# A change to a kernel

A Trainium2 kernel in raw Bass. Each change is traced through the code before it is run; then its result is given, and at the end why.

## The inputs

From the reference program:

~~~python
D_MODEL = 1024
BATCH = 1
SEQ = 512
DEPTH = 2
WINDOWS = (128, 512, 2048)
DILATIONS = (1, 4, 16)
N_GROUPS = 3
HEADS_PER_GROUP = 8
HEAD_DIM = 128
N_ATTN_HEADS = N_GROUPS * HEADS_PER_GROUP
ATTN_OUT_WIDTH = HEADS_PER_GROUP * HEAD_DIM
QKV_WIDTH = N_GROUPS * 3 * HEADS_PER_GROUP * HEAD_DIM
NUM_BUCKETS = 32
MAX_DISTANCE = 2048
LRU_WIDTH = D_MODEL
LRU_BLOCKS = 4
LRU_BLOCK_WIDTH = LRU_WIDTH // LRU_BLOCKS
LRU_CONV_WIDTH = 4
LRU_C = 8.0
D_FF = 3 * D_MODEL
FFN_CONV_WIDTH = 3
RMS_EPS = 1e-6
NEG_INF = -1e30
N_ATTN_LAYERS = (DEPTH + 1) // 2
N_LRU_LAYERS = DEPTH // 2
CHUNK = 64
Q_BLOCK = 128
N_MEM = 256
EPS = 1e-6
DA_HEADS = 4
DA_DIM = 64
DA_VDIM = 2 * DA_DIM
SB_HEADS = 4
SB_DIM = 64
MLA_HEADS = 4
MLA_NOPE = 64
MLA_ROPE = 32
MLA_V = 64
MLA_Q_RANK = 256
MLA_KV_RANK = 128
ROPE_THETA = 10000.0
MAX_DISTANCE_2 = 128
MEM_HEADS = 4
MEM_DIM = 64
D_FF_2 = 4 * D_MODEL
MIX_WIDTH = DA_HEADS * DA_VDIM + SB_HEADS * SB_DIM + MLA_HEADS * MLA_V
def setup_inputs(seed=0):
    out = dict(first_inputs(seed))
    for name, value in second_inputs(seed + 1).items():
        if name != "x":
            out[name + "_2"] = value
    return out
def setup_inputs(seed=0):
    import zlib
    import numpy as np
    out = dict(_drawn_inputs(seed))
    spreads = {}
    factors = {'lru_ga_b': 8.0,
     'lru_gx_b': 8.0,
     'rel_bias_2': 4.768,
     'mix_norm_g_2': 8.0,
     'da_q_norm_g_2': 8.0,
     'da_k_norm_g_2': 8.0,
     'da_lambda_2': 5.4,
     'da_subln_g_2': 8.0,
     'sb_out_g_2': 8.0,
     'mla_cq_norm_g_2': 8.0,
     'mla_ckv_norm_g_2': 8.0,
     'mla_q_norm_g_2': 8.0,
     'mla_k_norm_g_2': 8.0,
     'mla_out_g_2': 8.0,
     'memx_norm_g_2': 8.0,
     'mem_norm_g_2': 8.0,
     'mem_q_norm_g_2': 8.0,
     'mem_k_norm_g_2': 8.0,
     'ffn_norm_g_2': 6.582}
    for name, (base, spread) in spreads.items():
        noise = np.random.default_rng([zlib.crc32(name.encode()), seed]).standard_normal(out[name].shape)
        drawn = base * np.exp(spread * noise) if base else spread * noise
        out[name] = __import__('jax').numpy.asarray(drawn.astype(out[name].dtype))
    for name, factor in factors.items():
        out[name] = (out[name] * factor).astype(out[name].dtype)
    return out
~~~

## The kernel

This version passes the check below. Parts that the changes do not touch are left out, as marked.

~~~python
from contextlib import ExitStack, contextmanager
import numpy as np
import concourse.bass as bass
from concourse import mybir
F32 = mybir.dt.float32
F32R = mybir.dt.float32r
ACT = mybir.ActivationFunctionType
ALU = mybir.AluOpType
AX_X = mybir.AxisListType.X
P = 128
D = 1024
S = 512
KC = D // P
# ... lines 14 to 26 left out
LRU_ORDER = [(u[0], int(u[1])) for u in "x0 x1 x2 x3 x4 g0 x5 x6 g1 x7 y0 g2 y1 y2 y3 g3 y4 y5 y6 y7".split()]
LRU_OUTS = [u for u in LRU_ORDER if u[0] != "g"]
# ... lines 29 to 41 left out
F1_W = 2 * P - 1
F_W = F0_W + 2 * F1_W
F2_W = S + P - 1
RING_A, RING_B = 3, 4
BANKS_A, BANKS_B = 3, 2
AHEAD = 2
RING_F, AHEAD_F = 6, 5
PARAMS_ACT = 20
TOGETHER = 3
AHEAD_2 = 4
UNITS_ATTN, UNITS_FFN, UNITS_LRU = HEADS * 9 + KC, FF_BLOCKS * 3 * KC, 3 * KC + 4
LRU_FIRST = UNITS_ATTN + UNITS_FFN
SPLIT_RINGS = ((0, (0, 1, 2)), (UNITS_ATTN, (3, 4, 5, 2, 0, 1)), (LRU_FIRST, (3, 4, 5)),
               (LRU_FIRST + TOGETHER, (2, 0, 1)), (LRU_FIRST + len(LRU_ORDER), (1, 2, 0, 3, 4, 5)))
class Counts:
    def __init__(self, eng):
        self.eng = eng
        self.seen = {}
        self.base, self.looped = {}, {}
        self.scratch = [eng.alloc_register(f"wait{n}") for n in range(4)]
        self.turn = self.loops = 0
        self.units = self.outs = 0
        self.ring, self.slots, self.banks = "A", RING_A, BANKS_A
        self.bank_order, self.first_out = tuple(range(BANKS_A)), 0
        self.misc = None
    def __call__(self, name, k=1, lag=0):
        seen = self.seen[name] = self.seen.get(name, 0) + k
# ... lines 69 to 76 left out
    def loop(self, n, names):
# ... lines 78 to 82 left out
        before, looped = dict(self.seen), dict(self.looped)
        units, outs, misc = self.units, self.outs, self.misc
# ... lines 85 to 93 left out
        assert (self.units - units) % self.slots == 0 and (self.outs - outs) % self.banks == 0
        assert (self.units - units) % len(self.split_ring()[1]) == 0
        self.units, self.outs = units + n * (self.units - units), outs + n * (self.outs - outs)
# ... lines 97 to 101 left out
    def slot(self):
        return self.units % self.slots
    def split_ring(self):
        if self.ring == "B":
            return 0, tuple(range(RING_B))
        return [r for r in SPLIT_RINGS if r[0] <= self.units][-1]
    def split_slot(self):
        first, order = self.split_ring()
        return order[(self.units - first) % len(order)]
    def raw(self):
        return f"raw_{self.ring}{self.slot()}"
    def bank(self):
        return self.bank_order[(self.outs - self.first_out) % self.banks]
    def use_banks(self, *order):
        self.bank_order, self.first_out, self.banks = order, self.outs, len(order)
    def second_ring(self):
        self.ring, self.slots, self.banks = "B", RING_B, BANKS_B
        self.bank_order, self.first_out = tuple(range(BANKS_B)), 0
        self.units = self.outs = 0
# ... lines 121 to 196 left out
def build_program(nc, t, out):
    with ExitStack() as ctx:
        names = (
            [f"raw_A{n}" for n in range(RING_A)] + [f"raw_B{n}" for n in range(RING_B)] +
            "hi_split unit_ready ffn_ready acc_full acc_freed misc_act misc_dve "
# ... lines 202 to 204 left out
            "o_hi o_lo conv_begun conv_mid conv_done gelu_done hid32 hid_hi hid_lo "
            "gate_done xb_ready xb_hi xb_lo lam_act lam_dve gate_full r_done a_done w_mid w_done v_done mult_done b_mid scanned hs32 "
# ... lines 207 to 210 left out
        sems = {n: ctx.enter_context(nc.semaphore(n)) for n in names}
        def sb(name, shape, dt=F32, c=ctx):
            return c.enter_context(nc.sbuf_tensor("s_" + name, shape, dt))
        bank = [ctx.enter_context(nc.psum_tensor(f"acc{n}", [P, S], F32)) for n in range(3)]
        wide = [ctx.enter_context(nc.psum_tensor(f"wide{n}", [P, 2 * S], F32)) for n in range(2)]
        misc = ctx.enter_context(nc.psum_tensor("misc", [P, S], F32))
        acc = [*(b[:] for b in bank), wide[0][:, 0:S], wide[0][:, S:], wide[1][:, 0:S], wide[1][:, S:], misc[:]]
# ... lines 218 to 233 left out
        f_dram = nc.dram_tensor("bias_by_distance", [GROUPS * HEADS, F_W], F32, kind="Internal")
        b_dram = nc.dram_tensor("bias_by_head", [HEADS, (P + 1) * F_W], F32, kind="Internal")
        b2_dram = nc.dram_tensor("bias_by_head_2", [2 * HEADS_2, (P + 1) * F2_W], F32, kind="Internal")
# ... lines 237 to 241 left out
        f2_dram = nc.dram_tensor("bias_by_distance_2", [2 * HEADS_2, F2_W], F32, kind="Internal")
        mn_dram = nc.dram_tensor("memory_normed", [P, KC * N_MEM], F32, kind="Internal")
# ... lines 244 to 287 left out
        w_hi_a = w_hi + [sb(f"w_hi_f{n}", [P, KC, P], F32R, stage) for n in range(RING_F - RING_A)]
        w_lo_a = w_lo + [sb(f"w_lo_f{n}", [P, KC, P], F32R, stage) for n in range(RING_F - RING_A)]
# ... lines 290 to 292 left out
        xb_hi = sb("xb_hi", [P, KC, S], F32R, stage)
        xb_lo = sb("xb_lo", [P, KC, S], F32R, stage)
# ... lines 295 to 299 left out
        y2 = sb("y2", [P, KC, S], F32, stage)
# ... lines 301 to 361 left out
        po = bank[2]
# ... lines 363 to 378 left out
        def _(sp):
# ... lines 380 to 459 left out
            def ffn(layer, between=None):
# ... lines 461 to 479 left out
                with count.loop(FF_BLOCKS - 1,
                                "raw_A0 raw_A1 raw_A2 ffn_ready") as b:
# ... lines 482 to 484 left out
            def gate_unit(n):
                if past := count("ffn_ready", lag=3):
                    sp.wait_ge(sems["ffn_ready"], past)
# ... lines 488 to 492 left out
                count.units += 1
            for kind, n in LRU_ORDER:
                if kind == "g":
                    gate_unit(n)
                else:
                    n += KC * (kind == "y")
                    unit(w_in[:, :, n * P:(n + 1) * P], "ffn_ready")
            w_out = chunks(t["lru_w_out"].rearrange("a k n -> (a k) n"))
            for n in range(KC):
                unit(w_out[:, :, n * P:(n + 1) * P], "ffn_ready")
            ffn(1, second_constants)
            sp.wait_ge(sems["ffn_ready"], count("ffn_ready", 0))
# ... lines 505 to 553 left out
        def _(pool):
            count = Counts(pool)
            def unit(w_hi_of, w_lo_of):
                pool.wait_ge(sems["hi_split"], count("hi_split"))
                s, w = count.slot(), count.split_slot()
                pool.tensor_tensor(w_lo_of[w][:], raw[s][:], w_hi_of[w][:].bitcast(F32), ALU.subtract).then_inc(sems["unit_ready"], 1)
                pool.wait_ge(sems["unit_ready"], count("unit_ready"))
                count.units += 1
            with count.loop(UNITS_ATTN // RING_A,
                            "hi_split unit_ready") as i:
                for _ in range(RING_A):
                    unit(w_hi_a, w_lo_a)
            for _ in range(UNITS_ATTN % RING_A):
                unit(w_hi_a, w_lo_a)
            count("hi_split", 2 * UNITS_FFN + UNITS_LRU)
            def unit_by_halves():
                pool.wait_ge(sems["hi_split"], count("hi_split"))
# ... lines 571 to 575 left out
                count.units += 1
            count.second_ring()
            with count.loop((LAYERS * UNITS_LAYER + AHEAD_2) // RING_B,
                            "hi_split unit_ready") as i:
                for _ in range(RING_B):
                    unit_by_halves()
        @block.tensor
        def _(pe):
# ... lines 584 to 593 left out
            def three(out, ahi, alo, bhi, blo, start, stop, sem=None, **kw):
                mm(out, ahi, bhi, start=start, stop=False, **kw)
                mm(out, ahi, blo, start=False, stop=False, **kw)
                if sem:
                    mm(out, alo, bhi, start=False, stop=stop, **kw).then_inc(sems[sem], 1)
                    count(sem)
                else:
                    mm(out, alo, bhi, start=False, stop=stop, **kw)
            def unit(b_hi, b_lo, before=None, ready="unit_ready"):
                pe.wait_ge(sems[ready], count(ready))
                if past := count("acc_freed", lag=count.banks):
                    pe.wait_ge(sems["acc_freed"], past)
                s, o = count.split_slot(), acc[count.bank()]
                for k in range(KC):
                    if before:
                        before(k)
                    three(o, w_hi_a[s][:, k, :], w_lo_a[s][:, k, :], b_hi[:, k, :], b_lo[:, k, :], k == 0, k == KC - 1,
                          "acc_full" if k == KC - 1 else None)
                count.units += 1
                count.outs += 1
# ... lines 614 to 633 left out
            for c in range(KC):
# ... lines 635 to 638 left out
                turn4(bank[c % 2], [x_in[:, j, c * P:(c + 1) * P] for j in range(TT)], "t_done")
            n_dma = sum(copies * (1 + (at % P + rows - 1) // P) for at, rows, _, copies in COLS.values())
# ... lines 641 to 643 left out
            for c in range(COL_TILES):
                if past := count("cols_in", lag=2):
                    pe.wait_ge(sems["cols_in"], past)
                nc.tensor.transpose(bank[c % 2][:, 0:P], rows_in[:, c, :], ident).then_inc(sems["t_done"], 1)
# ... lines 648 to 673 left out
            def scores(c):
# ... lines 675 to 678 left out
                three(o[:, 0:S], q_hi[:, 0, q], q_lo[:, 0, q], k_hi[:, 0, :], k_lo[:, 0, :], True, True)
                for g in (1, 2):
                    three(o[:, S + (g - 1) * P:S + g * P], q_hi[:, g, q], q_lo[:, g, q], k_hi[:, g, q], k_lo[:, g, q],
# ... lines 682 to 685 left out
                    pe.wait_ge(sems["acc_freed"], past)
# ... lines 687 to 692 left out
            def pv():
# ... lines 694 to 696 left out
                for j in range(TT):
                    three(misc[:], v_hi[:, 0, j * P:(j + 1) * P], v_lo[:, 0, j * P:(j + 1) * P], pt_hi[:, j, :], pt_lo[:, j, :],
                          j == 0, False)
                for g in (1, 2):
                    for c in range(TT):
                        q = slice(c * P, (c + 1) * P)
                        three(misc[:, q], v_hi[:, g, q], v_lo[:, g, q], pt_hi[:, TT + g - 1, q], pt_lo[:, TT + g - 1, q],
# ... lines 704 to 711 left out
            def first_pair():
                slots, banks = [], []
                for n in range(2):
                    count("acc_freed")
                    slots.append(count.split_slot())
                    banks.append(acc[count.bank()])
                    count.units += 1
                    count.outs += 1
                for step in range(KC + 2):
                    if step < KC:
                        pe.wait_ge(sems["h_lo"], count("h_lo"))
                    for n, k in enumerate((step, step - 2)):
                        if 0 <= k < KC:
                            if k == 0:
                                pe.wait_ge(sems["unit_ready"], count("unit_ready"))
                            three(banks[n], w_hi_a[slots[n]][:, k, :], w_lo_a[slots[n]][:, k, :], h_hi[:, k, :], h_lo[:, k, :],
                                  k == 0, k == KC - 1, "acc_full" if k == KC - 1 else None)
# ... lines 729 to 759 left out
            with count.loop(HEADS - 1,
                            "acc_freed acc_full lo_ready misc_dve p_ready pv_full unit_ready v_turned wide_freed wide_full") as i:
# ... lines 762 to 764 left out
            for n in range(KC):
                unit(h_hi, h_lo, (lambda k: pe.wait_ge(sems["o_lo"], count("o_lo"))) if n == 0 else None)
# ... lines 767 to 774 left out
            def together(b_hi, b_lo, chunk):
                slots, banks = [], []
                for n in range(TOGETHER):
                    pe.wait_ge(sems["ffn_ready"], count("ffn_ready"))
                    pe.wait_ge(sems["acc_freed"], count("acc_freed", lag=count.banks))
                    slots.append(count.split_slot())
                    banks.append(acc[count.bank()])
                    count.units += 1
                    count.outs += 1
                for k in range(KC):
                    pe.wait_ge(sems[chunk], count(chunk))
                    for n in range(TOGETHER):
                        three(banks[n], w_hi_a[slots[n]][:, k, :], w_lo_a[slots[n]][:, k, :], b_hi[:, k, :], b_lo[:, k, :],
                              k == 0, k == KC - 1, "acc_full" if k == KC - 1 else None)
            def chunks_first(b_hi, b_lo, chunk):
                slots, banks = [], []
                for n in range(TOGETHER):
                    pe.wait_ge(sems["ffn_ready"], count("ffn_ready"))
                    pe.wait_ge(sems["acc_freed"], count("acc_freed", lag=count.banks))
                    slots.append(count.split_slot())
                    banks.append(acc[count.bank()])
                    for k in range(KC - 1):
                        if n == 0:
                            pe.wait_ge(sems[chunk], count(chunk))
                        three(banks[n], w_hi_a[slots[n]][:, k, :], w_lo_a[slots[n]][:, k, :], b_hi[:, k, :], b_lo[:, k, :],
                              k == 0, False)
                    count.units += 1
                    count.outs += 1
                pe.wait_ge(sems[chunk], count(chunk))
# ... lines 804 to 809 stand in the diff
                        unit(h_hi, h_lo, ready="ffn_ready")
                    chunks_first(hid_hi, hid_lo, "hid_lo")
                    for n in range(TOGETHER, KC):
                        unit(hid_hi, hid_lo, ready="ffn_ready")
                ff_block(0, TOGETHER)
                with count.loop(FF_BLOCKS - 1,
                                "acc_freed acc_full hid_lo ffn_ready") as b:
                    ff_block(b)
            output_stats(3 * KC - 1)
            count.use_banks(*banks_ffn)
            together(h_hi, h_lo, "h_lo")
# ... lines 821 to 823 left out
            def gates(n):
                pe.wait_ge(sems["xb_lo"], count("xb_lo", 2))
                pe.wait_ge(sems["ffn_ready"], count("ffn_ready"))
                w_hi_g, w_lo_g = (w[count.split_slot()][:].rearrange("p k n -> p (k n)") for w in (w_hi_a, w_lo_a))
                if n == 0:
                    take_misc(None)
                for g in range(4):
                    if n:
                        pe.wait_ge(sems["r_done"], 4 * (n - 1) + g + 1)
                    o = acc[banks_gates[g]]
                    for k in range(2):
                        c = 2 * P * (2 * (g // 2) + k) + P * (g % 2)
                        three(o, w_hi_g[:, c:c + P], w_lo_g[:, c:c + P], xb_hi[:, 2 * n + k, :], xb_lo[:, 2 * n + k, :],
                              k == 0, k == 1, "gate_full" if k else None)
                count.units += 1
            count.use_banks(*banks_lru)
            together(h_hi, h_lo, "h_lo")
            stats()
            for kind, n in LRU_ORDER[TOGETHER:]:
                if kind == "g":
# ... lines 844 to 850 stand in the diff
            count.use_banks(*banks_ffn2)
            together(h_hi, h_lo, "h_lo")
            stats()
            ffn()
            output_stats(2 * KC - 1)
            def layer(i):
                half = lambda m: slice(SUB * m, SUB * (m + 1))
                def product(o, terms, sem="acc_full"):
                    for n, (a, a2, b, b2) in enumerate(terms):
                        three(o, a, a2, b, b2, n == 0, n == len(terms) - 1, sem if n == len(terms) - 1 else None)
                def unit_of(rhs_hi, rhs_lo, n=S, before=None):
                    pe.wait_ge(sems["unit_ready"], count("unit_ready"))
                    if past := count("acc_freed", lag=count.banks):
                        pe.wait_ge(sems["acc_freed"], past)
                    s, o = count.slot(), bank[count.bank()]
                    for k in range(KC):
                        if before:
                            before(k)
                        three(o[:, 0:n], w_hi_b[s][:, k, :], w_lo_b[s][:, k, :], rhs_hi[:, k, :], rhs_lo[:, k, :],
                              k == 0, k == KC - 1, "acc_full" if k == KC - 1 else None)
                    count.units += 1
                    count.outs += 1
# ... lines 873 to 890 left out
                        pe.wait_ge(sems["acc_freed"], past)
                    turn4(misc, [vt2[:, j * P:(j + 1) * P] for j in range(TT)], "v_turned")
                def weigh_values(later=0):
# ... lines 894 to 898 left out
                    for j in range(TT):
                        q = slice(j * P, S)
                        three(po[:, q], vh[:, j, :], vl[:, j, :], ah[:, j, q], al[:, j, q], j == 0, j == TT - 1,
# ... lines 902 to 948 left out
                def first_units():
                    slots, banks = [], []
                    for n in range(3):
                        pe.wait_ge(sems["unit_ready"], count("unit_ready"))
                        if n < 2:
                            pe.wait_ge(sems["acc_freed"], count("acc_freed", lag=count.banks))
# ... lines 955 to 957 left out
                        slots.append(count.slot())
                        banks.append(bank[count.bank()] if n < 2 else po)
                        count.units += 1
                        count.outs += 1
                    for k in range(KC):
                        pe.wait_ge(sems["h_lo"], count("h_lo"))
                        for n in range(3):
                            three(banks[n][:], w_hi_b[slots[n]][:, k, :], w_lo_b[slots[n]][:, k, :], h_hi[:, k, :], h_lo[:, k, :],
                                  k == 0, k == KC - 1, "acc_full" if k == KC - 1 else None)
# ... lines 967 to 1057 left out
                def mla_values():
                    for j in range(TT):
                        r = slice(j * P, (j + 1) * P)
                        three(next_wide()[:, 0:HEADS_2 * SUB].rearrange("p (h c) -> p h c", h=HEADS_2), ckh[:, r], ckl[:, r],
                              values_of(w_hi_b), values_of(w_lo_b), True, True, "wide_full")
                def mla_products(h):
                    if past := count("acc_freed", lag=count.banks):
                        pe.wait_ge(sems["acc_freed"], past)
                    product(bank[count.bank()][0:MLA_W, :],
# ... lines 1067 to 1069 left out
                    count.outs += 1
                    if past := count("acc_freed", lag=count.banks):
                        pe.wait_ge(sems["acc_freed"], past)
                    product(bank[count.bank()][0:SUB, :], [(flat(w_hi_b, sv)[:, h * P:h * P + SUB],
                                                           flat(w_lo_b, sv)[:, h * P:h * P + SUB], ckh[:], ckl[:])])
                    count.outs += 1
                def mla_sums():
                    head_sum(ONES, MLA_W, squared="mla_sq")
                    pe.wait_ge(sems["mla_sq"], count("mla_sq"))
                    if past := count("acc_freed", lag=count.banks):
                        pe.wait_ge(sems["acc_freed"], past)
                    mm(bank[count.bank()][0:MLA_W, :], square[0:MLA_W, ONES, 0:MLA_W], sq[0:MLA_W, 1, :], start=True,
                       stop=True).then_inc(sems["acc_full"], 1)
                    count("acc_full")
                    count.outs += 1
                    if past := count("acc_freed", lag=count.banks):
                        pe.wait_ge(sems["acc_freed"], past)
                    o = bank[count.bank()][0:MLA_W, :]
                    mm(o, square[0:MLA_W, IDENT, 0:MLA_W], sd[0:MLA_W, 1, 0:S], start=True, stop=False)
                    mm(o, square[0:MLA_W, TURN, 0:MLA_W], vt2[0:MLA_W, :], start=False, stop=True).then_inc(sems["acc_full"], 1)
                    count("acc_full")
                    count.outs += 1
# ... lines 1092 to 1106 left out
                def mla_weigh(h, lag):
# ... lines 1108 to 1112 left out
                    for j in range(TT):
                        q = slice(j * P, S)
                        three(po[:, q], mla_vh[:, j, c], mla_vl[:, j, c], ah[:, j, q], al[:, j, q], j == 0, j == TT - 1,
# ... lines 1116 to 1135 left out
                count.units += 2
                def out_chunk(s, o, k):
                    three(o[:], w_hi_b[s][:, k, :], w_lo_b[s][:, k, :], ys_hi[:, k, :], ys_lo[:, k, :],
                          k == 0, k == KC - 1, "acc_full" if k == KC - 1 else None)
                pair = []
                for n in range(2):
                    pe.wait_ge(sems["unit_ready"], count("unit_ready"))
                    if past := count("acc_freed", lag=count.banks):
                        pe.wait_ge(sems["acc_freed"], past)
                    pair.append((count.slot(), bank[count.bank()]))
                    count.units += 1
                    count.outs += 1
                    for k in range(KC - 1):
                        if n == 0 and k == 3:
                            mla_weigh(HEADS_2 - 1, 0)
                        if n == 0:
                            pe.wait_ge(sems["o_lo"], count("o_lo"))
# ... lines 1153 to 1155 left out
                pe.wait_ge(sems["o_lo"], count("o_lo"))
# ... lines 1157 to 1166 left out
                def mem_scores(h):
                    m, c = half(h % 2), h // 2
                    for q in range(TT):
                        r = slice(q * P, (q + 1) * P)
                        three(next_wide()[:, 0:N_MEM], mq_hi[m, c, r], mq_lo[m, c, r], mk_hi[m, c, :], mk_lo[m, c, :],
                              True, True, "wide_full")
                mem_scores(0)
                for h in range(HEADS_2):
# ... lines 1175 to 1182 left out
                    for j in range(2):
                        c = slice(h // 2 * P, (h // 2 + 1) * P)
                        three(po[:], mv_hi[:, j, c], mv_lo[:, j, c], pm_hi[:, j, :], pm_lo[:, j, :], j == 0, j == 1,
                              "po_full" if j == 1 else None)
                pe.wait_ge(sems["o_lo"], count("o_lo", 2))
                for u in range(2):
                    pe.wait_ge(sems["unit_ready"], count("unit_ready"))
                    s = count.slot()
                    for n in range(4):
                        if past := count("acc_freed", lag=count.banks):
                            pe.wait_ge(sems["acc_freed"], past)
                        product(bank[count.bank()][:], [(flat(w_hi_b, s)[:, k * S + n * P:k * S + (n + 1) * P],
                                                      flat(w_lo_b, s)[:, k * S + n * P:k * S + (n + 1) * P],
                                                      om_hi[:, k, :], om_lo[:, k, :]) for k in range(2)])
                        count.outs += 1
                    count.units += 1
# ... lines 1199 to 1206 left out
                with count.loop(D_FF_2 // D - 1,
                                "acc_freed acc_full hid_lo unit_ready") as b:
# ... lines 1209 to 1211 left out
            with count.loop(LAYERS,
                            "mla_sq acc_freed acc_full h_lo hid_lo hn_lo hn_sq m_lo misc_act misc_dve kr_in o_lo "
# ... lines 1214 to 1217 left out
                pe.wait_ge(sems["acc_freed"], past)
# ... lines 1219 to 1224 left out
        def _(act):
# ... lines 1226 to 1228 left out
            def split(loads=1):
                if past := count("acc_full", 0):
                    act.wait_ge(sems["acc_full"], past)
                s, w = count.slot(), count.split_slot()
                act.wait_ge(sems[count.raw()], count(count.raw(), 16 * loads))
                dst, src = (w_hi_a[w], raw[s]) if count.ring == "A" else (w_hi_b[w], raw_b[s])
                fn(dst[:], src[:], ACT.Copy).then_inc(sems["hi_split"], 1)
                act.wait_ge(sems["hi_split"], count("hi_split"))
                count.units += 1
            def output(more=True):
                if more:
                    split()
                act.wait_ge(sems["acc_full"], count("acc_full"))
                count("acc_freed")
                count.outs += 1
            def freed():
                if past := count("acc_freed", 0):
                    act.wait_ge(sems["acc_freed"], past)
# ... lines 1247 to 1273 left out
            for _ in range(AHEAD):
# ... lines 1275 to 1362 left out
            with count.loop(HEADS - 2,
                            "acc_freed acc_full bias_in bias_spread exp_done hi_ready hi_split nmax_ready pt_hi raw_A0 raw_A1 raw_A2 "
# ... lines 1365 to 1373 left out
            def project(y, splits):
                for n in range(KC):
                    for _ in range(splits[n] - 1):
                        split()
                    if n == KC - 1:
                        nc.scalar.preload_act_table_set("natural_log_exp_and_others")
                    o = acc[count.bank()]
                    output()
                    if n < KC - 1:
                        freed()
                        square_of(y[:, n, :])
                    else:
                        square_of(o)
                split()
            project(y0, (1, 1, 1, 1, 1, 2, 2, 1))
# ... lines 1389 to 1391 left out
            def ffn(layer):
# ... lines 1393 to 1396 left out
                def ff_block(b, last=False):
# ... lines 1398 to 1413 left out
                    for n in range(KC):
                        if last and layer == 1 and n == KC - AHEAD_2 + 1:
                            count.second_ring()
                        if last and n == KC - 1:
                            nc.scalar.preload_act_table_set("natural_log_exp_and_others")
                        output(not last or layer == 0 or n < KC - AHEAD_F or n > KC - AHEAD_2)
                        if last:
                            freed()
                            square_of(y1[:, n, :])
                    if last and layer == 1:
                        split()
                ff_block(0)
                with count.loop(FF_BLOCKS - 2,
                                "acc_freed acc_full conv_begun conv_done gelu_done hi_split hid32 hid_hi raw_A0 raw_A1 "
                                "raw_A2") as b:
                    ff_block(b + 1)
                ff_block(FF_BLOCKS - 1, last=True)
# ... lines 1431 to 1437 left out
            act.wait_ge(sems["lam_act"], count("lam_act"))
            fn(lamc[:, 0, :], lamc[:, 0, :], ACT.Ln, bias=1.0).then_inc(sems["lam_act"], 1)
            act.wait_ge(sems["lam_act"], count("lam_act"))
            def conv_hi(c):
                act.wait_ge(sems["xb_ready"], count("xb_ready"))
                fn(xb_hi[:, c, :], xb[:, c, :], ACT.Copy).then_inc(sems["xb_hi"], 1)
                act.wait_ge(sems["xb_hi"], count("xb_hi"))
            lam = lambda j: lamc[:, 1, j:j + 1]
            def tiles(n):
                return [(2 * n + d, 2 * (n % 2) + d) for d in range(2)]
            acc_full0, acc_freed0 = count("acc_full", 0), count("acc_freed", 0)
            def split_next():
                u = count.units - LRU_FIRST
                if u > AHEAD_F:
                    kind, n = LRU_ORDER[u - 3]
                    if kind == "g":
                        act.wait_ge(sems["gate_full"], 4 * (n + 1))
                    else:
                        act.wait_ge(sems["acc_full"], acc_full0 + LRU_OUTS.index((kind, n)) + 1)
                split(2 if LRU_ORDER[u:u + 1] and LRU_ORDER[u][0] == "g" else 1)
            def sigmoids(n):
                if n >= 2:
                    act.wait_ge(sems["scanned"], n - 1)
                for g in range(4):
                    j, b = tiles(n)[g % 2]
                    act.wait_ge(sems["gate_full"], count("gate_full"))
                    fn((r4, i4)[g // 2][:, b, :], acc[banks_gates[g]], ACT.Sigmoid,
                       bias=col(("lru_ga_b", "lru_gx_b")[g // 2], j)).then_inc(sems["r_done"], 1)
# ... lines 1466 to 1470 left out
            def decays(n):
# ... lines 1472 to 1475 left out
                for _, b in tiles(n):
                    fn(r4[:, b, :], t4[:, b, :], ACT.Ln, scale=-1.0, bias=1.0).then_inc(sems["w_mid"], 1)
                    act.wait_ge(sems["w_mid"], count("w_mid"))
                for _, b in tiles(n):
                    fn(r4[:, b, :], r4[:, b, :], ACT.Exp, scale=-1.0).then_inc(sems["w_done"], 1)
                    act.wait_ge(sems["w_done"], count("w_done"))
            def roots(n):
                for _, b in tiles(n):
# ... lines 1484 to 1488 left out
                    act.wait_ge(sems["acc_freed"], acc_freed0 + LRU_OUTS.index(("y", j)) + 1)
                    fn(gate[:, j, :], gate[:, j, :], ACT.Gelu_apprx_tanh).then_inc(sems["gate_done"], 1)
                    act.wait_ge(sems["gate_done"], count("gate_done"))
            def gated_hi(js):
                for j in js:
                    act.wait_ge(sems["hs32"], count("hs32"))
                    fn(xb_hi[:, j, :], gate[:, j, :], ACT.Copy).then_inc(sems["o_hi"], 1)
                    act.wait_ge(sems["o_hi"], count("o_hi"))
            conv_hi(0)
            split_next()
            split_next()
            conv_hi(1)
            conv_hi(2)
            split_next()
            act.wait_ge(sems["lam_dve"], count("lam_dve", 2))
            sigmoids(0)
            split_next()
            conv_hi(3)
            split_next()
            tanhs(0)
            decays(0)
            split_next()
            conv_hi(4)
            conv_hi(5)
            split_next()
# ... lines 1514 to 1516 left out
            split_next()
            decays(1)
            split_next()
            roots(0)
            split_next()
            roots(1)
            sigmoids(2)
            split_next()
# ... lines 1525 to 1527 left out
            split_next()
            gelus(range(0, 3))
            split_next()
            split_next()
            gelus([3])
            sigmoids(3)
            split_next()
            tanhs(3)
            roots(2)
            gated_hi(range(0, 2))
            gelus(range(4, 6))
            split_next()
# ... lines 1540 to 1545 stand in the diff
            gated_hi(range(6, 8))
# ... lines 1547 to 1553 stand in the diff
            ffn(1)
            norm_pair(lambda c: col("mix_norm_g_2", c))
            def layer(i):
                def output(more=True, new=True):
                    if new and more:
                        split()
                    act.wait_ge(sems["acc_full"], count("acc_full"))
                    count("acc_freed")
                    count.outs += 1
                    freed()
# ... lines 1564 to 1746 left out
                def squared_output(rows, part, new):
                    if new:
                        split()
                    act.wait_ge(sems["acc_full"], count("acc_full"))
                    o = bank[count.bank()]
                    count("acc_freed")
                    count.outs += 1
# ... lines 1754 to 1758 left out
                def mla_hi(h):
                    head_rstd(MLA_W, MLA_W)
                    rs_k = sd[0:MLA_W, 1, S:2 * S]
                    act.wait_ge(sems["acc_full"], count("acc_full"))
                    fn(rs_k, bank[count.bank()][0:MLA_W, :], ACT.Ln, bias=eps[0:MLA_W, 0:1], scale=1.0 / MLA_W).then_inc(sems["mla_ln"], 1)
                    count("acc_freed")
                    count.outs += 1
# ... lines 1766 to 1771 left out
                    count("acc_full")
                    count("acc_freed")
                    count.outs += 1
# ... lines 1775 to 1855 left out
                def ff_block(b, last=False):
# ... lines 1857 to 1864 left out
                    for n in range(KC):
                        if last:
# ... lines 1867 to 1873 left out
                with count.loop(D_FF_2 // D - 1,
                                "acc_freed acc_full hi_split hid_hi hid_lo raw_B0 raw_B1 raw_B2 raw_B3 sq32") as b:
# ... lines 1876 to 1890 left out
        def _(dve):
# ... lines 1892 to 1894 left out
            def output():
                dve.wait_ge(sems["acc_full"], count("acc_full"))
# ... lines 1897 to 1942 left out
            for c in range(KC):
                dve.wait_ge(sems["t_done"], count("t_done"))
                nc.vector.tensor_copy(x[:, c, :], bank[c % 2][:]).then_inc(sems["x_ready"], 1)
                dve.wait_ge(sems["x_ready"], count("x_ready"))
            for c in range(COL_TILES):
                dve.wait_ge(sems["t_done"], count("t_done"))
                nc.vector.tensor_copy(cols[:, c * P:(c + 1) * P], bank[c % 2][:, 0:P]).then_inc(sems["cols_in"], 1)
# ... lines 1950 to 2033 left out
                        tt(tmp[:, 1, :], o[:], rstd[:], ALU.mult).then_inc(sems["acc_freed"], 1)
                        dve.wait_ge(sems["acc_freed"], count("acc_freed"))
                    else:
                        tt(as_residue(tmp[:, j % 2, :]), by_residue(o[:]), by_residue(rstd[:]), ALU.mult).then_inc(sems["acc_freed"], 1)
                        dve.wait_ge(sems["acc_freed"], count("acc_freed"))
# ... lines 2039 to 2048 left out
                tt(vt[:, 0, :], o[:], rstd[:], ALU.mult).then_inc(sems["acc_freed"], 1)
                dve.wait_ge(sems["acc_freed"], count("acc_freed"))
# ... lines 2051 to 2068 left out
                    tt(as_residue(vt[:, g, :]), by_residue(o[:]), by_residue(rstd[:]), ALU.mult).then_inc(sems["acc_freed"], 1)
                    dve.wait_ge(sems["acc_freed"], count("acc_freed"))
# ... lines 2071 to 2073 left out
            with count.loop(HEADS - 1,
                            "acc_freed acc_full bias_in exp_done hi_ready lo_ready misc_dve nmax_ready p_ready pt_hi "
# ... lines 2076 to 2079 left out
            for c in range(KC):
                dve.wait_ge(sems["o_hi"], count("o_hi"))
                tt(h_lo[:, c, :], attn_o[:, c, :], h_hi[:, c, :].bitcast(F32), ALU.subtract).then_inc(sems["o_lo"], 1)
                count("o_lo")
            def split_lo():
                dve.wait_ge(sems["hi_split"], count("hi_split"))
                s, w = count.slot(), count.split_slot()
                tt(w_lo_a[w][:], raw[s][:], w_hi_a[w][:].bitcast(F32), ALU.subtract).then_inc(sems["ffn_ready"], 1)
                count("ffn_ready")
                count.units += 1
            def project(y, los):
                for n in range(KC):
                    o = output()
                    if n == KC - 1:
                        add_square()
                        split_lo()
                        pe_square()
                        dve.wait_ge(sems["sq_ready"], count("sq_ready", 0))
                    nc.vector.tensor_copy(y[:, n, :], o).then_inc(sems["acc_freed"], 1)
                    dve.wait_ge(sems["acc_freed"], count("acc_freed"))
                    if 0 < n < KC - 1:
                        add_square()
                    for _ in range(los[n]):
                        split_lo()
            count.units += UNITS_ATTN
            count("hi_split", UNITS_ATTN)
            project(y0, (0, 0, 0, 0, 0, 1, 2, 1))
            count.use_banks(*banks_ffn)
            norm_pair(y0, lambda c: col("norm_mix_post", c), lambda c: col("norm_ffn_pre", c))
            def ffn(layer):
# ... lines 2110 to 2116 left out
                def ff_block(b, first=False, last=False):
                    for j in range(KC):
                        for s in range(2):
                            o = output()
                            tt(up[:, s, 2:2 + S], o[:], rstd[:], ALU.mult).then_inc(sems["acc_freed"], 1)
                            dve.wait_ge(sems["acc_freed"], count("acc_freed"))
                            split_lo()
# ... lines 2124 to 2135 left out
                    for n in range(KC):
                        o = output()
                        if first:
                            nc.vector.tensor_copy(y1[:, n, :], o).then_inc(sems["acc_freed"], 1)
                        else:
                            tt(y1[:, n, :], y1[:, n, :], o, ALU.add).then_inc(sems["acc_freed"], 1)
                        count("acc_freed")
                        if last and n:
                            add_square()
                        if not last or layer == 0 or n < KC - AHEAD_F:
                            split_lo()
                    if last:
                        pe_square()
                ff_block(0, first=True)
                with count.loop(FF_BLOCKS - 2,
                                "acc_freed acc_full conv_begun conv_done conv_mid gelu_done hi_split ffn_ready hid32 hid_hi hid_lo") as b:
                    ff_block(b + 1)
                ff_block(FF_BLOCKS - 1, last=True)
# ... lines 2154 to 2161 left out
                tt(xpad[:, 3:3 + S], o[:], rstd[:], ALU.mult).then_inc(sems["acc_freed"], 1)
                dve.wait_ge(sems["acc_freed"], count("acc_freed"))
# ... lines 2164 to 2176 left out
            def conv_lo(c):
                dve.wait_ge(sems["xb_hi"], count("xb_hi"))
                tt(xb_lo[:, c, :], xb[:, c, :], xb_hi[:, c, :].bitcast(F32), ALU.subtract).then_inc(sems["xb_lo"], 1)
                dve.wait_ge(sems["xb_lo"], count("xb_lo"))
# ... lines 2181 to 2184 left out
                tt(gate[:, j, :], o[:], rstd[:], ALU.mult).then_inc(sems["acc_freed"], 1)
                dve.wait_ge(sems["acc_freed"], count("acc_freed"))
            def inputs(n):
                dve.wait_ge(sems["r_done"], count("r_done", 4))
                for j, b in tiles(n):
                    tt(i4[:, b, :], i4[:, b, :], xb[:, j, :], ALU.mult).then_inc(sems["b_mid"], 1)
                    dve.wait_ge(sems["b_mid"], count("b_mid"))
            def ratios(n):
                for _, b in tiles(n):
# ... lines 2194 to 2199 left out
                    tt(i4[:, b, :], i4[:, b, :], t4[:, b, :], ALU.mult).then_inc(sems["b_mid"], 1)
                    dve.wait_ge(sems["b_mid"], count("b_mid"))
# ... lines 2202 to 2208 left out
            def gated_lo(j):
                dve.wait_ge(sems["o_hi"], count("o_hi"))
                tt(xb_lo[:, j, :], gate[:, j, :], xb_hi[:, j, :].bitcast(F32), ALU.subtract).then_inc(sems["o_lo"], 1)
                count("o_lo")
# ... lines 2213 to 2216 left out
            split_lo()
            conv_lo(1)
            conv(2)
            split_lo()
            conv(3)
            split_lo()
            conv_lo(2)
            conv(4)
            split_lo()
            conv_lo(3)
            conv(5)
            split_lo()
            split_lo()
            conv(6)
            conv_lo(4)
            split_lo()
            conv_lo(5)
            conv(7)
            inputs(0)
            ratios(0)
            split_lo()
            gate_out(0)
            inputs(1)
            ratios(1)
            split_lo()
            scans(0)
            split_lo()
# ... lines 2244 to 2247 left out
            split_lo()
            gate_out(2)
            gate_out(3)
            inputs(2)
            ratios(2)
            split_lo()
            gated(0)
            gated(1)
            gated(2)
            split_lo()
            split_lo()
# ... lines 2259 to 2264 stand in the diff
            gated_lo(1)
# ... lines 2266 to 2277 stand in the diff
            scans(3)
            gated(6)
# ... lines 2280 to 2286 stand in the diff
            norm_pair(y2, lambda c: col("norm_mix_post", KC + c), lambda c: col("norm_ffn_pre", KC + c))
            ffn(1)
            norm_pair(y1, lambda c: col("norm_ffn_post", KC + c), lambda c: col("mix_norm_g_2", c))
            dve.wait_ge(sems["rope_in"], count("rope_in", 32))
            def layer(i):
                def gain(name, per=1, j=0, rows=P):
                    return cols[0:rows, bass.ds(i * per + (COL[name] + j), 1)]
                def head_norm(tiles, name, per=1, rows=P, n=S, sem="hn_norm", by=None):
                    by = rs[0:rows, 0:n] if by is None else by
                    dve.wait_ge(sems["hn_rstd"], count("hn_rstd"))
                    for dst, src, j in tiles:
# ... lines 2298 to 2308 left out
                    tt(dst, o, rstd[rows, :], ALU.mult).then_inc(sems["acc_freed"], 1)
                    dve.wait_ge(sems["acc_freed"], count("acc_freed"))
# ... lines 2311 to 2432 left out
                    nc.vector.tensor_copy(mkv[:, n % 2, at:at + N_MEM], o[:, 0:N_MEM]).then_inc(sems["acc_freed"], 1)
                    dve.wait_ge(sems["acc_freed"], count("acc_freed"))
# ... lines 2435 to 2497 left out
                    stt(vt2[R, :], o[R, :], g, rope[R, 1, :], ALU.mult, ALU.mult).then_inc(sems["acc_freed"], 1)
                    dve.wait_ge(sems["acc_freed"], count("acc_freed"))
# ... lines 2500 to 2502 left out
                    dve.wait_ge(sems["acc_freed"], count("acc_freed"))
# ... lines 2504 to 2506 left out
                    tt(kr[R, :], tn[R, 1, :], rs_k[R, :], ALU.mult).then_inc(sems["acc_freed"], 1)
                    dve.wait_ge(sems["acc_freed"], count("acc_freed"))
                    o = output()
                    tt(tn[R, 0, :], o[R, :], rs[R, :], ALU.mult).then_inc(sems["acc_freed"], 1)
                    dve.wait_ge(sems["acc_freed"], count("acc_freed"))
                    head_lo(mla_k[h % 2][1], kr[R, :], mla_k[h % 2][0])
                    head_lo(mla_q[h % 2][1], tn[R, 0, :], mla_q[h % 2][0], MLA_W ** -0.5)
                def ys(chunks):
                    for c in chunks:
                        dve.wait_ge(sems["o_hi"], count("o_hi"))
                        tt(ys_lo[:, c, :], yo[:, c, :], ys_hi[:, c, :].bitcast(F32), ALU.subtract).then_inc(sems["o_lo"], 1)
                        count("o_lo")
# ... lines 2519 to 2556 left out
                        tt(x[:, n, :], x[:, n, :], o[:], ALU.add).then_inc(sems["acc_freed"], 1)
# ... lines 2558 to 2595 left out
                for c in range(2):
                    dve.wait_ge(sems["o_hi"], count("o_hi"))
                    tt(om_lo[:, c, :], om[:, c, :], om_hi[:, c, :].bitcast(F32), ALU.subtract).then_inc(sems["o_lo"], 1)
                    count("o_lo")
# ... lines 2600 to 2605 left out
                def ff_block(b, last=False):
# ... lines 2607 to 2611 left out
                        stt(u2[:, n % 2, :], o[:], 0.0, rstd[:], ALU.max, ALU.mult).then_inc(sems["acc_freed"], 1)
                        dve.wait_ge(sems["acc_freed"], count("acc_freed"))
# ... lines 2614 to 2621 left out
                        tt(x[:, n, :], x[:, n, :], o[:], ALU.add).then_inc(sems["acc_freed"], 1)
# ... lines 2623 to 2655 left out
~~~

## The check

Each version is built for the chip and then run in the instruction-level simulator with its race detector on. The run must end, and the outputs must be finite and agree with the reference within bounds. A version can fail by a data race, a semaphore race, a deadlock, NaN or inf, wrong values, a read of memory that it has not written, or a refusal by the build. The simulator fills memory that was never written with NaN and refuses most reads of bytes that still belong to an earlier tile.

## Change 1, to the kernel above

~~~diff
--- before.py
+++ after.py
@@ -804,6 +804,31 @@
                 for n in range(TOGETHER):
                     three(banks[n], w_hi_a[slots[n]][:, KC - 1, :], w_lo_a[slots[n]][:, KC - 1, :], b_hi[:, KC - 1, :],
                           b_lo[:, KC - 1, :], False, True, "acc_full")
+            def gated_units():
+                slots, banks = [], []
+                def begin():
+                    pe.wait_ge(sems["ffn_ready"], count("ffn_ready"))
+                    pe.wait_ge(sems["acc_freed"], count("acc_freed", lag=count.banks))
+                    slots.append(count.split_slot())
+                    banks.append(acc[count.bank()])
+                    count.units += 1
+                    count.outs += 1
+                def chunk(n, k):
+                    three(banks[n], w_hi_a[slots[n]][:, k, :], w_lo_a[slots[n]][:, k, :], xb_hi[:, k, :], xb_lo[:, k, :],
+                          k == 0, k == KC - 1, "acc_full" if k == KC - 1 else None)
+                begin()
+                begin()
+                for k in range(KC // 2):
+                    pe.wait_ge(sems["o_lo"], count("o_lo"))
+                    chunk(0, k)
+                    chunk(1, k)
+                begin()
+                for k in range(KC // 2):
+                    chunk(2, k)
+                for k in range(KC // 2, KC):
+                    pe.wait_ge(sems["o_lo"], count("o_lo"))
+                    for n in range(TOGETHER):
+                        chunk(n, k)
             def ffn():
                 def ff_block(b, done=0):
                     for j in range(done, 2 * KC):
@@ -844,7 +869,7 @@
                     gates(n)
                 else:
                     unit(h_hi, h_lo, ready="ffn_ready")
-            together(xb_hi, xb_lo, "o_lo")
+            gated_units()
             for n in range(TOGETHER, KC):
                 unit(xb_hi, xb_lo, ready="ffn_ready")
             output_stats(2 * KC - 1)
@@ -1540,6 +1565,7 @@
             split_next()
             gated_hi(range(2, 4))
             decays(3)
+            split_next()
             gated_hi(range(4, 6))
             roots(3)
             gelus(range(6, 8))
@@ -1547,7 +1573,7 @@
             count("acc_full", len(LRU_OUTS))
             count("acc_freed", len(LRU_OUTS))
             count.outs += len(LRU_OUTS)
-            project(y2, (3, 1, 1, 1, 1, 1, 1, 1))
+            project(y2, (2, 1, 1, 1, 1, 1, 1, 1))
             count.use_banks(*banks_ffn2)
             norm_pair(lambda c: col("norm_ffn_pre", KC + c))
             stats()
@@ -2259,6 +2285,7 @@
             gate_out(4)
             gated(3)
             split_lo()
+            inputs(3)
             gate_out(5)
             scans(2)
             gated_lo(0)
@@ -2266,12 +2293,12 @@
             split_lo()
             split_lo()
             gate_out(6)
-            inputs(3)
             gated(4)
             gated(5)
             gated_lo(2)
             gated_lo(3)
             ratios(3)
+            split_lo()
             gated_lo(4)
             gated_lo(5)
             gate_out(7)
@@ -2280,7 +2307,7 @@
             gated(7)
             gated_lo(6)
             gated_lo(7)
-            for _ in range(3):
+            for _ in range(2):
                 split_lo()
             project(y2, (0, 1, 1, 1, 1, 1, 1, 1))
             count.use_banks(*banks_ffn2)
~~~

### Trace

1. Hunks, in order.
 - PE: new `gated_units()`. It touches `ffn_ready`, `acc_freed`, `o_lo`, `acc_full`, three accumulator banks, three weight slots and `xb_hi`/`xb_lo`.
 - PE: the call replaces `together(xb_hi, xb_lo, "o_lo")`.
 - ACT: one more `split_next()` after `decays(3)`; `project(y2, (3, ...))` becomes `(2, ...)`. This touches `hi_split`, raw, and one `w_hi` slot.
 - DVE: `inputs(3)` moves before `gate_out(5)` (`r_done`, `b_mid`, `i4`). One `split_lo()` moves after `ratios(3)`, and the closing loop shrinks from 3 to 2.

2. ACT unit numbers, relative to LRU_FIRST. The first `project` makes 10 splits and a final one for 8 outputs, which raises the lead from 2 to 5, so the LRU section starts at unit 5. The printed calls, plus the one standing at the head of the diff hunk, number 17 and cover units 5..21. The old `project(y2)` made 10 + 1 = 11, ending at 33 = 28 + 5, so the left-out lines hold no further split. New: unit 22 in `split_next`, then 9 + 1 = 10 in `project`, again ending at 33.

3. DVE unit numbers. It starts at 5 (los sum 4, plus the one at n == KC-1). The printed `split_lo` calls before the old closing loop number 17: units 5..21. Then came 3, then 8 inside `project`: 33. New: unit 22 after `ratios(3)`, 23 and 24 in the loop of 2, then 8. The total holds.

4. Can `split_next` run for u = 22? `LRU_ORDER[u - 3]` is index 19, `("y", 7)`, which is in range; u = 23 would not be. It waits `acc_full0 + 16`. `LRU_ORDER[22:23]` is empty, so `split(1)`, and SP's matching `unit(w_out...)` is an ordinary unit. Loads agree.

5. Which slot does unit 22 write? From unit 3 the order is (2, 0, 1): unit 17 gets slot 1, 18 gets 2, 19 gets 0. From unit 20 the order is (1, 2, 0, 3, 4, 5): 20 gets 1, 21 gets 2, 22 gets 0. Slot 0 was last read by unit 19, y7, and the wait is for exactly y7's `acc_full`. DVE's write of `w_lo` slot 0 waits `hi_split` for unit 22, which follows that wait. No overwrite under a running matmul.

6. Does raw for unit 22 arrive? SP waits `ffn_ready` lagged by 3, thus unit 19. DVE's `split_lo` for 19 is the one after `gate_out(4)` and `gated(3)`, well ahead. Raw slot 22 % 3 = 19 % 3 had both readers finished by then, since DVE's subtract waits for the ACT split first.

7. Can ACT's new wait deadlock? It needs PE's y7. y7 needs `ffn_ready` 19 and `acc_freed` lagged by the bank count. `banks_lru` is left out, but the lagged wait in `together` and its three open banks call for at least 3, so y7 needs at most y4 freed. `gate_out(4)` stands before DVE's unit 19. PE reaches y7 without waiting for anything later on DVE.

8. DVE's `split_lo` for 22 waits for ACT to pass `decays(3)`. Parts of `decays` are left out; could it need DVE work beyond `ratios(3)`? In the passing order `gated_lo(4)`, next after `ratios(3)`, already waited for `gated_hi(4)`, which followed `decays(3)` on ACT. So anything `decays(3)` needs from DVE lies at or before `ratios(3)`. No cycle there.

9. `inputs(3)`: does its `r_done` wait of 16 arrive at the earlier place? DVE has just finished unit 19, whose `hi_split` comes from ACT's `split_next` right after `sigmoids(3)`. All 16 are already in hand.

10. Which bytes does `inputs(3)` touch? `tiles(3)` gives j = 6, 7 and b = 2, 3. `scans(2)`, which it now passes, works with `tiles(2)`, b = 0, 1. Group 1's use of b = 2, 3 must be finished: `sigmoids(3)` wrote those tiles after `scanned` reached 2. `scans(1)` can only be in the left-out lines before this place, since 0, 2 and 3 are printed. `xb[6]` and `xb[7]` were written by `conv(6)` and `conv(7)` long before; reading earlier exposes no later write. `b_mid` in the printed lines is waited on only by DVE, counted in its own order, and each product is followed by its wait, so `ratios(3)` and `scans(3)` still follow complete data.

11. `gated_units`, first trips. `begin()` twice takes units 20 and 21, slots 1 and 2, with `ffn_ready` from DVE's two splits before `gate_out(6)`. With three banks the lag asks for y5 and y6 freed: `gate_out(5)`, `gate_out(6)`. Then k = 0..3 waits `o_lo` once each, and both units use that chunk. DVE produces `gated_lo(0..3)` without needing the PE's out units.

12. Third `begin()`: unit 22, slot 0, `ffn_ready` from the moved split, and at three banks y7 freed by `gate_out(7)`. On DVE that stands after `gated_lo(4)` and `gated_lo(5)`. Do those need PE? They need only ACT's `gated_hi(4, 6)`, which comes after the new split and hence after y7, already issued. PE simply blocks until `gate_out(7)`. Nothing DVE or ACT does up to `gated_lo(7)` waits for out units. Closed.

13. Chunks 0..3 of unit 2 follow waits already made by the same queue. k = 4..7 wait `o_lo` once each: 8 in total, as before. Each unit starts its own bank with k == 0 and ends at k == 7. The Trainium skill's PSUM page says a start flag clears the written-bits of its own bank only; the three banks are distinct, so the late start of bank 2 leaves the partial sums of the other two. `acc_full` rises in the order 0, 1, 2, matching DVE's `output()` order; the matmul page has matmuls completing in program order.

14. `project` tail. ACT makes 23 and 24 at n = 0 before awaiting `acc_full`; DVE's loop of two consumes them before its first `output()`. Unit 25 is slot 5. Unit 26, slot 1, comes at n = 2 after two outputs have been awaited, unit 20 included; 27, slot 2, comes after three; 28, slot 0, after four, unit 22 included. These are the old positions from unit 23 on, so whatever shares memory with slots 3 to 5 sees no new order.

15. Weighing. No fault appears. The riskiest new access is the early write of `w_hi`/`w_lo` slot 0 for unit 22, closed by `act.wait_ge(sems["acc_full"], acc_full0 + LRU_OUTS.index((kind, n)) + 1)` with y7, and DVE's `hi_split` wait. The new cross-engine waits form no cycle. What remains uncertain lies in left-out bodies such as `scans` and `roots`. The forecast is that the version passes.

Verdict before the run: it passes the check (chance of passing: 91 in 100).

### Result

The version passed the check. It also gave the right result on a Trainium2 chip.

## Why change 1 passed

A near version failed with a data race:

~~~text
RaceCondition: Single-core race (core 0)
WRITE(s_w_hi_f2) without proper synchronization with prior op READ(s_i4) which is DVE instruction #900, but this WRITE is only synchronized with DVE instructions through #898.
Prior Instruction I-18006 : DVE TensorScalarPtr wait:S[b_mid]>=13 out=[dt.float32@s_xb_set+2048:[[4096, 128], [1, 512]]] in=[dt.float32@s_a4_set:[[2048, 128], [1, 512]], 0, dt.float32@s_i4_set:[[2048, 128], [1, 512]]] op0=AluOpType.mult reverse0=False op1=AluOpType.add reverse1=False apply_transpose=False is_tensor_scalar_addr=False is_scalar_tensor_tensor=True is_tensor_tensor_scan=True negate_second_output=False  update:S[b_mid]++1
[cut]
~~~

From that version to this one (the hunks that bear on the fault; 5 others are left out):

~~~diff
--- before.py
+++ after.py
@@ -53,5 +53,5 @@
 LRU_FIRST = UNITS_ATTN + UNITS_FFN
 SPLIT_RINGS = ((0, (0, 1, 2)), (UNITS_ATTN, (3, 4, 5, 2, 0, 1)), (LRU_FIRST, (3, 4, 5)),
-               (LRU_FIRST + TOGETHER, (2, 0, 1)), (LRU_FIRST + len(LRU_ORDER), (3, 4, 5, 1, 2, 0)))
+               (LRU_FIRST + TOGETHER, (2, 0, 1)), (LRU_FIRST + len(LRU_ORDER), (1, 2, 0, 3, 4, 5)))
 class Counts:
     def __init__(self, eng):
@@ -1449,7 +1474,6 @@
             def split_next():
                 u = count.units - LRU_FIRST
-                last = u - 3 if u < len(LRU_ORDER) else u - 6
-                if u > AHEAD_F and (u < len(LRU_ORDER) or u >= len(LRU_ORDER) + TOGETHER):
-                    kind, n = LRU_ORDER[last]
+                if u > AHEAD_F:
+                    kind, n = LRU_ORDER[u - 3]
                     if kind == "g":
                         act.wait_ge(sems["gate_full"], 4 * (n + 1))
@@ -1541,15 +1565,14 @@
             split_next()
             gated_hi(range(2, 4))
+            decays(3)
             split_next()
-            decays(3)
             gated_hi(range(4, 6))
             roots(3)
             gelus(range(6, 8))
-            split_next()
             gated_hi(range(6, 8))
             count("acc_full", len(LRU_OUTS))
             count("acc_freed", len(LRU_OUTS))
             count.outs += len(LRU_OUTS)
-            project(y2, (1, 1, 1, 1, 1, 1, 1, 1))
+            project(y2, (2, 1, 1, 1, 1, 1, 1, 1))
             count.use_banks(*banks_ffn2)
             norm_pair(lambda c: col("norm_ffn_pre", KC + c))
~~~

The easiest place to break is the early split of unit 22, now issued before `roots(3)` and the last gelus. `SPLIT_RINGS` puts units 20, 21 and 22 in slots 1, 2 and 0. Slot 0 was last read by unit 19, y7, and `LRU_ORDER[u - 3]` makes ACT wait for that unit's `acc_full`.

The near version's ring began `(3, 4, 5, 1, 2, 0)`, so its unit 22 went to slot 5, which is `w_hi_f2`. Its `split_next` skipped the wait for that unit, since 22 is below `len(LRU_ORDER) + TOGETHER` = 23. It ran straight after `gated_hi(range(2, 4))`. DVE issues `scans(2)` after `gated(3)`, and nothing made ACT wait for it.

The message shows `s_w_hi_f2` written against a scan reading `s_i4`. The output offset 2048 in `s_xb_set` is chunk 4, the first tile of `scans(2)`. The overlap of the two buffers comes from the message, as the allocation lines are left out.

In the passing version slots 3, 4 and 5 are units 23 to 25, split inside `project(y2, ...)`. They follow `gated_hi(range(6, 8))`, whose `hs32` wait covers `gated(7)`, issued after `scans(3)`. The deciding rule comes from code and message: a slot over scratch may be written only after the scratch's last reader is waited for.

The trace in hindsight. The forecast was right. Step 5 decided it: unit 22 takes slot 0, and y7's `acc_full` guards it. The recount agrees: 17 splits cover units 5 to 21 on ACT and on DVE, and both end at 33. Step 14 closed slots 3 to 5 by their old positions from unit 23 on; it named neither `i4` nor the `hs32` wait that orders them. Steps 7, 11 and 12 inferred or assumed the size of `banks_lru`, and steps 8 and 10 leaned on left-out parts of `decays` and the place of `scans(1)`. The pass settles those doubts for the simulator; the chip run gave the right result.

To carry over. When a weight split is moved earlier in a ring whose slots partly overlie scratch tiles, compute the slot of that unit and find the wait that covers the scratch's last reader, as well as the one for the slot's last matmul.
